# A change to a kernel

A Trainium2 kernel in Tile. Each change is traced through the code before it is run; then its result is given, and at the end why.

## The inputs

From the reference program:

~~~python
D_MODEL = 1024
BATCH = 1
SEQ = 2048
DEPTH = 1
CHUNK = 64
NORM_EPS = 1e-6
ATT_HEADS = 8
ATT_HEAD_DIM = 64
ATT_WIDTH = ATT_HEADS * ATT_HEAD_DIM
LEFT_CHUNKS = 8
BAND_CHUNKS = LEFT_CHUNKS + 1
MAX_REL_DIST = 256
N_REL = 2 * MAX_REL_DIST + 1
MLSTM_HEADS = 4
MLSTM_HEAD_DIM = 128
MLSTM_WIDTH = MLSTM_HEADS * MLSTM_HEAD_DIM
CONV_WIDTH = 4
D_FF = 4 * D_MODEL
IN_SIZES = (ATT_WIDTH, ATT_WIDTH, ATT_WIDTH,
            MLSTM_WIDTH, MLSTM_WIDTH, MLSTM_WIDTH, MLSTM_WIDTH,
            MLSTM_HEADS, MLSTM_HEADS,
            D_MODEL, D_MODEL)
D_IN = 3 * ATT_WIDTH + 4 * MLSTM_WIDTH + 2 * MLSTM_HEADS + 2 * D_MODEL
kernel_name = "hybrid_gated_chunkattn_mlstm_block"
_drawn_inputs = setup_inputs
def setup_inputs(seed: int = 0) -> dict:
    key = jax.random.key(seed)
    ks = jax.random.split(key, 16)
    f32 = jnp.float32
    nrm = lambda k, shape, scale: jax.random.normal(k, shape, f32) * scale
    return {
        "x": nrm(ks[0], (BATCH, SEQ, D_MODEL), 1.0),
        "mix_norm_g": 1.0 + nrm(ks[1], (DEPTH, D_MODEL), 0.02),
        "w_in": nrm(ks[2], (DEPTH, D_MODEL, D_IN), D_MODEL ** -0.5),
        "conv_w": nrm(ks[3], (DEPTH, CONV_WIDTH, 2 * MLSTM_WIDTH), CONV_WIDTH ** -0.5),
        "conv_b": nrm(ks[4], (DEPTH, 2 * MLSTM_WIDTH), 0.01),
        "b_igate": nrm(ks[5], (DEPTH, MLSTM_HEADS), 0.1),
        "b_fgate": 3.0 + 3.0 * jax.random.uniform(ks[6], (DEPTH, MLSTM_HEADS), f32),
        "rel_bias": nrm(ks[7], (DEPTH, ATT_HEADS, N_REL), 0.2),
        "mh_norm_g": 1.0 + nrm(ks[8], (DEPTH, MLSTM_WIDTH), 0.02),
        "w_att_proj": nrm(ks[9], (DEPTH, ATT_WIDTH, D_MODEL), ATT_WIDTH ** -0.5),
        "w_mlstm_proj": nrm(ks[10], (DEPTH, MLSTM_WIDTH, D_MODEL), MLSTM_WIDTH ** -0.5),
        "w_out": nrm(ks[11], (DEPTH, D_MODEL, D_MODEL), D_MODEL ** -0.5),
        "ffn_norm_g": 1.0 + nrm(ks[12], (DEPTH, D_MODEL), 0.02),
        "w_up": nrm(ks[13], (DEPTH, D_MODEL, D_FF), D_MODEL ** -0.5),
        "w_down": nrm(ks[14], (DEPTH, D_FF, D_MODEL), D_FF ** -0.5),
        "final_norm_g": 1.0 + nrm(ks[15], (D_MODEL,), 0.02),
    }
def setup_inputs(seed=0):
    import zlib
    import numpy as np
    out = dict(_drawn_inputs(seed))
    spreads = {}
    factors = {'mix_norm_g': 4.739,
     'conv_b': 64.0,
     'b_igate': 200.0,
     'rel_bias': 6.763,
     'mh_norm_g': 78.421,
     'ffn_norm_g': 11.096,
     'final_norm_g': 22.894}
    for name, (base, spread) in spreads.items():
        noise = np.random.default_rng([zlib.crc32(name.encode()), seed]).standard_normal(out[name].shape)
        drawn = base * np.exp(spread * noise) if base else spread * noise
        out[name] = __import__('jax').numpy.asarray(drawn.astype(out[name].dtype))
    for name, factor in factors.items():
        out[name] = (out[name] * factor).astype(out[name].dtype)
    return out
~~~

## The kernel

This version passes the check below. Parts that the changes do not touch are left out, as marked.

~~~python
import concourse.bass as bass
import concourse.tile as tile
from concourse import mybir
F32 = mybir.dt.float32
F32R = mybir.dt.float32r
BF16 = mybir.dt.bfloat16
AF = mybir.ActivationFunctionType
ALU = mybir.AluOpType
P = 128
D = 1024
S = 2048
T = 512
NB = S // T
NT = T // P
KT = D // P
AH, AD = 8, 64
MH = 4
FF = 4096
EPS = 1e-6
NEG = -1e30
C0 = 0.25 / 128.0 ** 0.5
C1 = 0.5 / 128.0 ** 0.5
NS = NB // 2
N_W = 44
N_G, N_O, N_F = 2, 2, 8
N_EARLY = 4
N_Q = N_G + N_O + 2 * N_F
PLACES = ("x", "y", "z", "x", "z", "x", "x")
class Event:
    def __init__(self):
        self.at = None
class Pool:
    def __init__(self, items):
        self.free = [((0.0, "sp"), n, i) for n, i in enumerate(items)]
        self.n = len(items)
class Banks(Pool):
    def __init__(self, items):
        super().__init__(items)
        self.want = 2
        self.held = 0
class Thread:
    def __init__(self, gen, prio, n, at):
        self.gen, self.prio, self.n, self.at = gen, prio, n, at
        self.req = None
class Flow:
    SLACK = 800.0
    LAT = dict(pe=dict(act=190.0, dve=190.0, pool=190.0),
               act=dict(pe=220.0, act=130.0, dve=130.0, pool=180.0),
               dve=dict(pe=220.0, act=130.0, dve=130.0, pool=155.0), pool=dict(pe=290.0, act=130.0, dve=60.0),
               sp=dict())
    def __init__(self):
        self.now = (0.0, "sp")
        self.clock = dict(pe=0.0, act=0.0, dve=0.0, pool=0.0, sp=0.0)
        self.ready, self.blocked = [], []
        self.count = 0
    def spawn(self, gen, prio=2):
        th = Thread(gen, prio, self.count, self.now)
        self.count += 1
        self._step(th, None)
    def set(self, ev):
        ev.at = self.now
    def put(self, pool, *items):
        for i in items:
            pool.free.append((self.now, pool.n, i))
            pool.n += 1
    def put_dense(self, pool, *items):
        self.put(pool, *items)
        pool.held -= len(items)
    def _grant(self, th):
        kind, r = th.req[0], th.req
        if kind == "wait":
            if any(e.at is None for e in r[1]):
                return False, None
            th.at = max([th.at] + [e.at for e in r[1]])
# ... lines 75 to 108 left out
    def run(self):
        while self.ready or self.blocked:
            moved = True
            while moved:
                moved = False
                for th in sorted(self.blocked, key=lambda x: (x.prio, x.n)):
                    ok, value = self._grant(th)
                    if ok:
# ... lines 117 to 119 left out
                        moved = True
            if not self.ready and not self.blocked:
                break
            if not self.ready:
                raise RuntimeError("no thread can go on")
            best = None
            for th in self.ready:
                t, frm = th.at
                for e in th.req[0].split("|"):
                    start = t + self.LAT[frm].get(e, 0.0)
                    if e == "pe" and th.prio < 5:
                        start += self.SLACK
                    key = (max(self.clock[e], start), th.prio, th.n)
                    if best is None or key < best[0]:
                        best = (key, th, e)
            (start, _, _), th, e = best
# ... lines 136 to 142 left out
def act_ns(n, ps=False, ap=0):
    return (51 if ps else 93) + 0.834 * n + 93 * ap
def dve_ns(n):
    return 70 + 1.042 * n
def dve2_ns(n):
    return 70 + 0.55 * n
class Layer:
    def __init__(self, tc, pool, psum, io):
        self.tc, self.nc, self.io = tc, tc.nc, io
        self.fl = Flow()
        self.make_tiles(pool, psum)
    def make_tiles(self, pool, psum):
        nc = self.nc
        f32 = lambda name, *shape: pool.tile([P, *shape], F32, name=name)
        f32r = lambda name, *shape: pool.tile([P, *shape], F32R, name=name)
        self.wsplit = Pool([f32r(f"wsp{i}", 2, 1024) for i in range(3)])
        self.wraw = Pool([f32(f"wraw{i}", 1024) for i in range(4)])
        self.rpool = Pool([f32r(f"r{i}", 2, T) for i in range(28)])
        self.bias = Pool([f32(f"bias{i}", 640) for i in range(2)])
        self.sc = Pool([(f32(f"sc{i}", 640), f32(f"scs{i}", 4)) for i in range(4)])
        self.temp = Pool([f32(f"tmp{i}", 516) for i in range(6)])
        self.ctx = Pool([f32(f"ctx{i}", 516) for i in range(16)])
        self.banks = Banks([psum.tile([P, 512], F32, name=f"bank{i}") for i in range(8)])
        self.const = f32("const", 2, P)
        self.ident, self.tri = self.const[:, 0], self.const[:, 1]
        self.ones = f32("ones", 2)
        self.identb = pool.tile([P, P], BF16, name="identb")
        self.maskb = pool.tile([P, 1, P], BF16, name="maskb")
        self.gw = f32r("gw", KT, 40)
        self.sel = f32("sel", 8)
        self.bif = f32("bif", NT, 8)
        self.cvw = f32("cvw", 8, 5)
        self.gcol = f32("gcol", 3, KT)
        self.ghead = f32("ghead", MH)
        self.half = f32("half", 4)
        self.hist = f32("hist", 8, 3)
        self.cst = [f32(f"cst{h}", 129) for h in range(MH)]
        self.mtt = f32r("mtt", T)
        self.nsel = f32r("nsel", 8)
        self.cum = [pool.tile([16, 192], F32, name=f"cum{i}") for i in range(2)]
        self.ms = f32("ms", NT + 1, MH)
        self.sm = {n: f32(f"g_{n}", 16) for n in
                   ("lf", "a", "e", "d", "s", "s2", "p", "bc", "bl", "u", "um", "ml", "mt")}
        self.gf = f32("g_gf", NT, 8)
        self.ex = f32("g_ex", 4, 16)
        self.hs = Pool([f32(f"hs{i}", 8, NT) for i in range(2)])
        self.rr = {n: f32(f"r_{n}", NT) for n in ("x", "z0", "z1")}
        self.mid = [f32(f"mid{i}", NT) for i in range(2)]
        self.mid2 = [f32(f"mie{i}", NT) for i in range(2)]
    def setup(self):
        nc, io = self.nc, self.io
        nc.vector.memset(self.half, -0.5)
        nc.vector.memset(self.ones, 1.0)
        yield "sp", 50
        nc.sync.dma_start(self.gcol, io["gcol"].rearrange("p (a b) -> p a b", a=3))
        self.fl.set(self.ev_gain)
        yield "wait", [self.blk[0]["xn"][3]]
        yield "sp", 700
        nc.sync.dma_start(self.const, io["consts"].rearrange("p (a b) -> p a b", a=2))
        self.fl.set(self.ev_const)
    def setup_late(self):
        nc, io, fl = self.nc, self.io, self.fl
        (raw,) = yield "get", self.temp, 1
        gwr = raw[:, :64].rearrange("p (a b) -> p a b", a=KT)
        yield "sp", 60, 2200
        nc.sync.dma_start(raw[:, :64], io["gw"])
        yield "dve", 300
        zero = raw[:, 64:384]
        nc.vector.memset(zero, 0.0)
        nc.vector.tensor_copy(self.gw.rearrange("p a b -> p (a b)"), zero)
        nc.vector.tensor_copy(self.gw[:, :, 0:8], gwr)
        nc.vector.tensor_sub(self.gw[:, :, 32:40], gwr, self.gw[:, :, 0:8].bitcast(F32))
        nc.vector.memset(raw[:, :512], 0.0)
        nc.vector.tensor_copy(self.mtt, raw[:, :512])
        fl.put(self.temp, raw)
        yield "sp", 300, 2200
        nc.sync.dma_start(self.sel, io["sel"])
        nc.sync.dma_start(self.bif[:, 0, 0:4], io["b_i"].to_broadcast([P, 4]))
        nc.sync.dma_start(self.bif[:, 0, 4:8], io["b_f"].to_broadcast([P, 4]))
        nc.sync.dma_start(self.cvw, io["cvw"].rearrange("p (a b) -> p a b", a=8))
        nc.sync.dma_start(self.ghead, io["ghead"])
        yield "dve", 1000
        nc.vector.tensor_copy(self.bif[:, 1:, :], self.bif[:, 0:1, :].to_broadcast([P, NT - 1, 8]))
        nc.vector.tensor_copy(self.identb, self.ident)
        nc.vector.tensor_scalar(self.maskb[:, 0], self.tri, 1.0, -NEG, op0=ALU.subtract, op1=ALU.mult)
        nc.vector.tensor_scalar(self.nsel, self.sel, -1.0, None, op0=ALU.mult)
        nc.vector.tensor_scalar(self.ghead, self.ghead, 0.5, None, op0=ALU.mult)
        nc.vector.memset(self.hist, 0.0)
        nc.vector.memset(self.ms, 0.0)
        for h in range(MH):
            nc.vector.memset(self.cst[h], 0.0)
        for i in range(2):
            nc.vector.memset(self.cum[i], -3e38)
    def loader(self):
        fl, io = self.fl, self.io
        i = 0
        for s in range(NS):
            for n in range(2 * N_W):
                (raw,) = yield "get", self.wraw, 1
                fl.spawn(self.split_w(i, io["w"][n % N_W], raw), 0)
                i += 1
            for q in range(N_Q):
                if s == 0 and q >= N_EARLY:
                    raws, evs = [], [Event() for _ in range(4)]
                    fl.spawn(self.quad_w(i, q, raws, evs), 0)
                    for n in range(4):
                        (raw,) = yield "get", self.wraw, 1
                        raws.append(raw)
                        fl.spawn(self.load_w(io["wf"][q, n], raw, evs[n]), 0)
                else:
                    if s == 0:
                        yield "wait", self.td_ev[q]
                    wf, td = io["wf"][q], self.td[q].ap()
                    for n, src in enumerate((wf[0], wf[2], td[0], td[1], wf[3], td[2], td[3])):
                        (raw,) = yield "get", self.wraw, 1
                        fl.spawn(self.split_w(i + n, src, raw), 0)
                i += 7
    def sum_w(self, q):
        fl, V = self.fl, self.nc.vector
        for h in range(2):
            got = yield "get", self.ctx, 4
            a, b, c, d = (x[:, :512] for x in got)
            wf, td = (t[:, :, h * 512:h * 512 + 512] for t in (self.io["wf"][q], self.td[q].ap()))
            kept = [Event() for _ in range(4)]
            for n, x in ((0, a), (1, c), (3, d), (2, b)):
                yield "sp", 900, 2000
                self.nc.sync.dma_start(x, wf[n])
            for n, dst, x, y in ((0, a, c, a), (2, c, d, c), (1, a, d, a), (3, b, b, a)):
                if n == 1:
                    yield "wait", [kept[0]]
                yield "dve", dve_ns(512)
                V.tensor_sub(dst, x, y)
                fl.spawn(self.store(td[n], dst, kept[n]), 1)
            yield "wait", kept
            fl.put(self.ctx, *got)
            fl.set(self.td_ev[q][h])
    def load_w(self, src, raw, ev):
        yield "sp", 1750, 2000
        self.nc.sync.dma_start(raw, src)
        self.fl.set(ev)
    def split_w(self, i, src, raw):
        yield "sp", 1750, 2000
        self.nc.sync.dma_start(raw, src)
        yield from self.split_now(i, raw)
        self.fl.put(self.wraw, raw)
    def slot_w(self, i):
        if i > 0:
            yield "wait", [self.wgot[i - 1]]
        (w,) = yield "get", self.wsplit, 1
        self.fl.set(self.wgot[i])
        return w
    def split_now(self, i, raw):
        fl, nc = self.fl, self.nc
        w = yield from self.slot_w(i)
        yield "act", act_ns(1024)
        nc.scalar.copy(w[:, 0], raw)
        yield "dve", dve_ns(1024)
        nc.vector.tensor_sub(w[:, 1], raw, w[:, 0].bitcast(F32))
        self.wtile[i] = w
        fl.set(self.wev[i])
    def quad_w(self, i, q, raws, evs):
        fl, V = self.fl, self.nc.vector
        spilt = [Event() for _ in range(4)]
        def keep(n, raw):
            yield "sp", 1750, 2000
            self.nc.sync.dma_start(self.td[q].ap()[n], raw)
            fl.set(spilt[n])
        yield "wait", [evs[0]]
        a = raws[0]
        yield from self.split_now(i, a)
        yield "wait", [evs[1]]
        b = raws[1]
        yield "dve", dve_ns(1024)
        V.tensor_sub(a, b, a)
        fl.spawn(keep(0, a), 1)
        yield "wait", [evs[2]]
        c = raws[2]
        yield from self.split_now(i + 1, c)
        yield from self.split_now(i + 2, a)
        yield "wait", [evs[3], spilt[0]]
        d = raws[3]
        yield "dve", dve_ns(1024)
        V.tensor_sub(a, d, a)
        fl.spawn(keep(1, a), 1)
        yield from self.split_now(i + 3, a)
        yield from self.split_now(i + 4, d)
        yield "dve", dve_ns(1024)
        V.tensor_sub(b, d, b)
        fl.put(self.wraw, d)
        fl.spawn(keep(2, b), 1)
# ... lines 333 to 343 left out
    def next_w(self):
        i = self.wi
        self.wi += 1
        yield "wait", [self.wev[i]]
        return self.wtile[i]
    def mm3(self, ps, lh, ll, rh, rl, first, last):
        mm = self.nc.tensor.matmul
        mm(ps, lh, rh, start=first, stop=False)
        mm(ps, lh, rl, start=False, stop=False)
        mm(ps, ll, rh, start=False, stop=last)
    def feature_tile(self, srcs, evs, parts=1):
        fl = self.fl
        w = yield from self.next_w()
        wv = w.rearrange("p a (k c) -> p a k c", k=KT)
        got = []
        n = KT // parts
        for k in range(KT):
            if k % n == 0:
                got += (yield "dense", self.banks, 1)
            if evs[k] is not None:
                yield "wait", [evs[k]]
            yield "pe", 681
# ... lines 366 to 369 left out
    def token_tiles(self, srcs, evs, after):
        fl = self.fl
        bank = [None] * NT
        nw = len(srcs) // 2
        for i in range(nw):
            w = yield from self.next_w()
            wv = w.rearrange("p a (k c) -> p a k c", k=2)
            for t in range(NT):
                if i == 0:
                    (bank[t],) = yield "dense", self.banks, 1
                for k in range(2):
                    g = 2 * i + k
                    if evs[g] is not None:
                        yield "wait", [evs[g]]
                    yield "pe", 681
# ... lines 385 to 390 left out
    def pair_tile(self, srcs, evs):
        fl = self.fl
# ... lines 393 to 395 left out
        for n in range(2):
            got += (yield "dense", self.banks, 1)
            for k in range(4):
                if evs[k] is not None:
                    yield "wait", [evs[k]]
                yield "pe", 681
# ... lines 402 to 404 left out
    def quad(self, A, aev, after, release):
        fl = self.fl
        bank, clear = {}, {}
        mm = self.nc.tensor.matmul
        for m, z in enumerate(PLACES):
            w = yield from self.next_w()
            wv = w.rearrange("p a (k n c) -> p a k n c", k=4, n=2)
            for n in range(2):
                new = (z, n) not in bank
                if new:
                    (bank[z, n],) = yield "get", self.banks, 1
# ... lines 416 to 418 left out
                for k in range(4):
                    if aev[m][k] is not None:
                        yield "wait", [aev[m][k]]
                    yield "pe", 681
                    a = A[m][k]
                    for x, y in ((0, 0), (0, 1), (1, 0)):
                        mm(ps, wv[:, x, k, n], a[:, y], start=new and k == 0 and x == y == 0,
                           stop=k == 3 and x == 1, skip_group_check=True)
                clear[z, n] = after(m, n, ps)
            fl.put(self.wsplit, w)
            if release:
                fl.put(self.rpool, *A[m])
    def dense(self):
        fl = self.fl
        none = [None] * KT
        for b in range(NB):
            s, B = b // 2, self.blk[b]
# ... lines 436 to 440 left out
            vs = xs if b > 0 else B["xg"]
            yield from self.token_tiles(vs, B["xn"], lambda t, bk: self.evac_v(b, t, bk))
            yield "wait", [self.ev_late]
            (bk,) = yield "get", self.banks, 1
            for k in range(KT):
                yield "pe", 433
                for j in range(2):
                    self.nc.tensor.matmul(bk[:40], self.gw[:, k], vs[k][:, j],
                                          start=k == 0 and j == 0, stop=k == KT - 1 and j == 1)
            fl.spawn(self.gates(b, bk), 1)
            yield from self.token_tiles(vs, none, lambda t, bk: self.evac_mv(b, t, bk))
# ... lines 452 to 465 left out
            if b % 2 == 1:
                G = self.operands()
# ... lines 468 to 483 left out
            O, U = self.operands(), self.operands()
# ... lines 485 to 497 left out
            for i in range(N_F):
                yield from self.quad(*U, self.after_up(s, i), release=i == N_F - 1)
                if i == N_F - 2:
                    D = [self.operands() for _ in range(4)]
# ... lines 502 to 508 left out
    def operands(self):
        return [[None] * 4 for _ in range(7)], [[Event() for _ in range(4)] for _ in range(7)]
    def norm_in(self, b):
        fl, nc = self.fl, self.nc
        B = self.blk[b]
        r = self.rr["x"]
        xt, ev = [], [Event() for _ in range(KT)]
        if b == 0:
            (tot,) = yield "get", self.ctx, 1
            xt = yield "get", self.ctx, KT
            B["xg"] = yield "get", self.rpool, KT
            B["xs"] = yield "get", self.rpool, KT
            fl.set(B["xs_ev"])
            for k in range(KT):
                fl.spawn(self.square_in(b, k, xt[k], tot, ev), 0)
        else:
            (slot,) = yield "get", self.sc, 1
            tot = slot[0]
            for k in range(KT):
                if k > 0:
                    (x,) = yield "get", self.sc, 1
                else:
                    x = slot
                yield "sp", 900, 2000
                nc.sync.dma_start(x[0][:, :T], self.io["xt"][b, k])
                yield "act", act_ns(T)
                nc.scalar.square(x[0][:, :T], x[0][:, :T])
                if k > 0:
                    yield "dve", dve_ns(T)
                    nc.vector.tensor_add(tot[:, :T], tot[:, :T], x[0][:, :T])
                    fl.put(self.sc, x)
                fl.set(ev[k])
        yield "wait", ev
        (bk,) = yield "get", self.banks, 1
        yield "pe", 900
        for t in range(NT):
            nc.tensor.matmul(bk[:, 2 * t:2 * t + 2], tot[:, t * P:(t + 1) * P], self.ones,
                             start=True, stop=True)
        if b == 0:
            fl.put(self.ctx, tot)
        else:
            fl.put(self.sc, slot)
        yield "dve", 75
        nc.vector.tensor_scalar(r, bk[:, :2 * NT].rearrange("p (t a) -> p t a", a=2)[:, :, 0], 1.0 / D, EPS,
                                op0=ALU.mult, op1=ALU.add)
        fl.put(self.banks, bk)
        yield "pool", 960
        nc.gpsimd.tensor_tensor(r, r, self.half, op=ALU.pow)
        if b == 0:
            fl.set(self.ev_r)
            yield "wait", [self.ev_const]
        if b % 2 == 1:
            yield "wait", [self.blk[b - 1]["xs_free"]]
        elif b > 0:
            yield "wait", [self.taken[b // 2 - 1]]
        (bk,) = yield "get", self.banks, 1
        yield "pe", 1080
        for t in range(NT):
            nc.tensor.matmul(bk[:, t * P:(t + 1) * P], r[:, t:t + 1].to_broadcast([P, P]), self.ident,
                             start=True, stop=True)
        done = [Event() for _ in range(KT)]
        for k in range(KT):
            if b > 0:
                (dst,) = yield "get", self.rpool, 1
                B["xs"].append(dst)
                (x,) = yield "get", self.sc, 1
                xt.append(x)
            fl.spawn(self.scale_in(b, k, xt[k], bk, B["xs"][k], done[k]), 2)
        if b > 0:
            fl.set(B["xs_ev"])
        yield "wait", done
        fl.put(self.banks, bk)
    def square_in(self, b, k, x, tot, ev):
        fl, nc = self.fl, self.nc
        dst, g = self.blk[b]["xg"][k], self.gcol[:, 0, k:k + 1]
        yield "sp", 900, 2000
        nc.sync.dma_start(x[:, :T], self.io["xt"][b, k])
        yield "wait", [self.ev_gain]
        yield "act", act_ns(T, ap=1)
        nc.scalar.mul(dst[:, 0], x[:, :T], g)
        yield "dve", dve_ns(574)
        nc.vector.scalar_tensor_tensor(dst[:, 1], x[:, :T], g, dst[:, 0].bitcast(F32), op0=ALU.mult,
                                       op1=ALU.subtract)
        fl.set(self.blk[b]["xn"][k])
        if k > 0:
            (tmp,) = yield "get", self.temp, 1
        else:
            tmp = tot
        yield "act", act_ns(T)
        nc.scalar.square(tmp[:, :T], x[:, :T])
        if k > 0:
            yield "wait", [ev[k - 1]]
            yield "dve", dve_ns(T)
            nc.vector.tensor_add(tot[:, :T], tot[:, :T], tmp[:, :T])
            fl.put(self.temp, tmp)
        fl.set(ev[k])
    def scale_in(self, b, k, slot, bk, dst, ev):
        fl, nc = self.fl, self.nc
        if b == 0:
            x = slot[:, :T]
        else:
            x = slot[0][:, :T]
            yield "sp", 900, 2000
            nc.sync.dma_start(x, self.io["xt"][b, k])
        yield "dve", dve_ns(574)
        nc.vector.scalar_tensor_tensor(x, x, self.gcol[:, 0, k:k + 1], bk, op0=ALU.mult, op1=ALU.mult)
        fl.set(ev)
        fl.spawn(self.store(self.xnd[b].ap()[k], x, self.xn_kept[b][k]), 2)
        yield from self.split(x, dst)
        fl.set(self.blk[b]["xn" if b > 0 else "xs_done"][k])
        yield "wait", [self.xn_kept[b][k]]
        fl.put(self.ctx if b == 0 else self.sc, slot)
    def split(self, src, dst, scale=1.0):
        yield "act", act_ns(T)
        if scale == 1.0:
            self.nc.scalar.copy(dst[:, 0], src)
        else:
            self.nc.scalar.mul(dst[:, 0], src, scale)
        yield "dve", dve_ns(T)
        if scale == 1.0:
            self.nc.vector.tensor_sub(dst[:, 1], src, dst[:, 0].bitcast(F32))
        else:
            self.nc.vector.scalar_tensor_tensor(dst[:, 1], src, scale, dst[:, 0].bitcast(F32),
                                                op0=ALU.mult, op1=ALU.subtract)
    def attention(self, b):
        fl, B = self.fl, self.blk[b]
        pt = yield "get", self.rpool, 3
        B["pt"] = Pool(pt)
        B["v"] = yield "get", self.rpool, 4
        fl.set(B["v_slots"])
        B["kq"] = {}
        for j in range(4):
            (B["mix"][j],) = yield "get", self.rpool, 1
            if b > 0:
                (vo,) = yield "get", self.rpool, 1
                yield "wait", self.blk[b - 1]["v_spilt"]
                yield "sp", 900, 2000
                src = self.vdram[b - 1].ap().bitcast(F32)[:, :, j * 256:j * 256 + 256]
                self.nc.sync.dma_start(vo.bitcast(F32).rearrange("p a (t c) -> p (a t) c", c=256),
                                       src.rearrange("t p c -> p t c"))
                B["vo"][j] = vo
            for i in range(2):
                h = 2 * j + i
                k, q = yield "get", self.rpool, 2
                B["kq"][h] = (k, q)
                fl.set(B["kq_ev"][h])
                fl.spawn(self.head(b, h), 1)
        fl.set(B["kq_all"])
        yield "wait", B["head_done"]
        fl.put(self.rpool, *pt)
        if b + 1 < NB:
            yield "wait", B["v_spilt"]
        fl.put(self.rpool, *B["v"])
    def evac_v(self, b, t, bk):
        fl, nc, B = self.fl, self.nc, self.blk[b]
        yield "wait", [B["v_slots"]]
        v = B["v"][t].rearrange("p a c -> p (a c)").rearrange("p (h a c) -> p h a c", h=AH, a=2)
        src = bk.rearrange("p (h c) -> p h c", h=AH)
        if b == 0:
            r = self.rr["x"][:, t:t + 1]
            yield "wait", [self.ev_r]
            yield "act", act_ns(512, True, 1)
            nc.scalar.mul(v[:, :, 0], src, r)
            yield "dve", dve_ns(574)
            nc.vector.scalar_tensor_tensor(v[:, :, 1], src, r, v[:, :, 0].bitcast(F32), op0=ALU.mult,
                                           op1=ALU.subtract)
        else:
            yield "act", act_ns(512, True)
            nc.scalar.copy(v[:, :, 0], src)
            yield "dve", dve_ns(512)
            nc.vector.tensor_sub(v[:, :, 1], src, v[:, :, 0].bitcast(F32))
        fl.put_dense(self.banks, bk)
        fl.set(B["v_ev"][t])
        if b + 1 < NB:
            yield "sp", 900, 2000
            nc.sync.dma_start(self.vdram[b].ap().bitcast(F32)[t],
                              B["v"][t].rearrange("p a c -> p (a c)").bitcast(F32))
            fl.set(B["v_spilt"][t])
    def evac_q(self, b, j, bk):
        fl, nc, B = self.fl, self.nc, self.blk[b]
# ... lines 689 to 704 left out
        fl, nc, B = self.fl, self.nc, self.blk[b]
# ... lines 706 to 718 left out
    def spill_k(self, b, h, k):
        yield "sp", 900, 2000
        self.nc.sync.dma_start(self.kdram[b].ap().bitcast(F32)[h], k[:, 1].bitcast(F32))
        self.fl.set(self.blk[b]["k_spilt"][h])
    def head(self, b, h):
        fl, nc, B = self.fl, self.nc, self.blk[b]
        k, q = B["kq"][h]
        if b > 0:
            yield "wait", [self.blk[b - 1]["k_spilt"][h]]
            yield "sp", 900, 2000
            nc.sync.dma_start(k[:, 0].bitcast(F32), self.kdram[b - 1].ap().bitcast(F32)[h])
        (bias,) = yield "get", self.bias, 1
        yield "sp", 1500, 2000
        rb = self.io["rb"]
        nc.sync.dma_start(bias, bass.AP(rb.tensor, h * 768, [[1, P], [1, 640]]))
        yield "pool", 180
# ... lines 735 to 751 left out
    def unit(self, b, h, u, k, q, bias, done):
        fl, nc, B = self.fl, self.nc, self.blk[b]
        sct = yield "get", self.sc, 2
        prob, evs = {}, []
        for n in range(2):
# ... lines 757 to 759 left out
            fl.spawn(self.scores(b, i, k, q, bias, sct[n], evs[n]), 1)
        first = {i: (4 if b == 0 else i) for i in prob}
        i0 = 2 * u
        cols = []
        for kt in range(min(first.values()), i0 + 6):
            use = [i for i in prob if first[i] <= kt <= i + 4]
            cols.append((kt, use))
        cols.sort(key=lambda c: (-len(c[1]), c[0]))
# ... lines 768 to 777 left out
        for pc, sl in zip(pieces, slots):
            pev.append(Event())
            fl.spawn(self.turn(pc, sl, prob, first, pev[-1]), 1)
        yield "wait", pev
        fl.put(self.sc, *sct)
# ... lines 783 to 819 left out
    def scores(self, b, i, k, q, bias, sct, ev):
        fl, nc = self.fl, self.nc
# ... lines 822 to 851 left out
        fl.set(ev)
    def turn(self, piece, slot, prob, first, ev):
        fl, nc = self.fl, self.nc
        (bk,) = yield "get", self.banks, 1
# ... lines 856 to 858 left out
        for kt, use in piece:
            for i in use:
                c = (kt - first[i]) * P
                nc.tensor.transpose(bk[:, o:o + P], prob[i][0][:, c:c + P], self.ident)
                o += P
# ... lines 864 to 869 left out
    def gates(self, b, bk):
        fl, nc, B, sm = self.fl, self.nc, self.blk[b], self.sm
        V = nc.vector
# ... lines 873 to 980 left out
    def recurrence(self, b):
        fl, B = self.fl, self.blk[b]
        B["mv"] = yield "get", self.ctx, NT
        fl.set(B["mv_slots"])
        for h in range(MH):
            B["ctx"][h] = yield "get", self.ctx, 6
            fl.set(B["ctx_ev"][h])
            fl.spawn(self.rec_head(b, h), 1)
        yield "wait", B["mix_ev"][4:]
        fl.put(self.ctx, *B["mv"])
    def evac_mv(self, b, t, bk):
        fl, nc, B = self.fl, self.nc, self.blk[b]
# ... lines 993 to 996 left out
        src = bk.rearrange("p (h c) -> p h c", h=MH)
# ... lines 998 to 1004 left out
    def evac_conv_q(self, b, h, bk):
        return self.evac_conv(b, h, 0, bk)
    def evac_conv_k(self, b, h, bk):
        return self.evac_conv(b, h, 1, bk)
    def evac_conv(self, b, h, which, bk):
        fl, nc, B = self.fl, self.nc, self.blk[b]
# ... lines 1011 to 1036 left out
    def evac_og(self, b, h, bk):
        fl, nc, B = self.fl, self.nc, self.blk[b]
        yield "wait", [B["ctx_ev"][h]]
        dst = B["ctx"][h][2][:, :512]
        yield "act", act_ns(512, True)
        nc.scalar.activation(dst, bk, AF.Tanh, scale=0.5)
        fl.put_dense(self.banks, bk)
        yield "pool", 670
        nc.gpsimd.tensor_scalar(dst, dst, 1.0, self.ghead[:, h:h + 1], op0=ALU.add, op1=ALU.mult)
        fl.set(B["og_ev"][h])
    def rec_head(self, b, h):
        fl, nc, B = self.fl, self.nc, self.blk[b]
# ... lines 1049 to 1134 left out
    def rec_out(self, n, bk, nd, hs, c, ev):
        fl, nc = self.fl, self.nc
        yield "act", act_ns(129, True, 1)
        nc.scalar.mul(nd, bk[:, 260:389], self.ex[:, 1, n:n + 1])
        yield "dve", dve_ns(129)
        nc.vector.tensor_add(nd, bk[:, 0:129], nd)
        fl.put(self.banks, bk)
        (tmp,) = yield "get", self.temp, 1
        yield "act", act_ns(128, False, 1)
        nc.scalar.activation(tmp[:, :P], nd[:, :P], AF.Square, accum_out=hs[:, 2, c:c + 1])
        fl.put(self.temp, tmp)
        fl.set(ev)
    def evac_ga(self, b, j, bk):
        fl, nc, B = self.fl, self.nc, self.blk[b]
        (g,) = yield "get", self.ctx, 1
        yield "act", act_ns(512, True)
        nc.scalar.activation(g[:, :512], bk, AF.Tanh, scale=0.5)
        fl.put_dense(self.banks, bk)
        B["ga"][j] = g
        fl.set(B["ga_ev"][j])
    def evac_att(self, b, j, bk):
        fl, nc, B = self.fl, self.nc, self.blk[b]
        yield "wait", [B["ga_ev"][j]]
        g = B["ga"][j]
        yield "dve", dve_ns(512)
        nc.vector.scalar_tensor_tensor(g[:, :512], g[:, :512], 1.0, bk, op0=ALU.add, op1=ALU.mult)
        fl.put_dense(self.banks, bk)
        fl.spawn(self.store(self.projd.ap()[2 * (b % 2), j], g[:, :512], self.proj_ev[b // 2][0][j, b % 2],
                            self.ctx, g), 1)
    def evac_rec(self, b, j, bk):
        fl = self.fl
        (t,) = yield "get", self.temp, 1
        yield "act", act_ns(512, True)
        self.nc.scalar.copy(t[:, :512], bk)
        fl.put_dense(self.banks, bk)
        kept = self.proj_ev[b // 2][1][j, b % 2]
        fl.spawn(self.store(self.projd.ap()[2 * (b % 2) + 1, j], t[:, :512], kept), 1)
        yield "wait", [kept]
        fl.put(self.temp, t)
    def take_xn(self, s, k, A, aev):
        fl, V = self.fl, self.nc.vector
        got = yield "get", self.ctx, 5
        a11, a12, a21, a22, s1 = (x[:, :512] for x in got)
        for b, j, a in ((0, k, a11), (0, 4 + k, a12), (1, k, a21), (1, 4 + k, a22)):
            yield "wait", [self.xn_kept[2 * s + b][j]]
            yield "sp", 900, 2000
            self.nc.sync.dma_start(a, self.xnd[2 * s + b].ap()[j])
        done = []
        for m, dst, x, y in ((0, a11, None, None), (1, a12, None, None), (2, s1, a21, a22), (5, a21, a11, a21),
# ... lines 1184 to 1186 left out
            if m == 4:
                yield "wait", [aev[1][k]]
            if x is not None:
                yield "dve", dve_ns(512)
                (V.tensor_add if m == 2 else V.tensor_sub)(dst, x, y)
# ... lines 1192 to 1195 left out
    def take_split(self, src, m, k, A, aev, scale=1.0):
        (r,) = yield "get", self.rpool, 1
        A[m][k] = r
        yield from self.split(src, r, scale)
        self.fl.set(aev[m][k])
    def combine(self, finish):
        fl, nc = self.fl, self.nc
        held = [{}, {}]
        ev = [{n: Event() for n in ("p1", "p5", "u2")} for _ in range(2)]
        def copied(n, name, ps, clear):
            (t,) = yield "get", self.ctx, 1
            held[n][name] = t
            yield "act", act_ns(512, True)
            nc.scalar.copy(t[:, :512], ps)
            fl.set(clear)
            fl.set(ev[n][name])
        def summed(n, name, to, ps, clear):
            yield "wait", [ev[n][name]]
            t = held[n][name]
            yield "dve", dve_ns(512)
            nc.vector.tensor_add(t[:, :512], ps, t[:, :512])
            if clear is None:
                fl.put(self.banks, ps)
            else:
                fl.set(clear)
            yield from finish(n, to, t, None)
        def last(n, ps):
            (t,) = yield "get", self.ctx, 1
            yield from finish(n, "a21", t, ps)
# ... lines 1225 to 1242 left out
    def spread(self, tiles, evs, k, dst, out, to=None, scale=1.0):
        fl, V = self.fl, self.nc.vector
        def send(m, x):
            if to is None:
                fl.spawn(self.store(dst[m, k], x, out[m][k]), 1)
            else:
                fl.spawn(self.take_split(x, m, k, *to, scale), 1)
# ... lines 1250 to 1272 left out
        send(6, a22)
        ready = out if to is None else to[1]
        yield "wait", [ready[m][k] for m in range(7)]
        fl.put(self.temp, *got)
        fl.put(self.ctx, *tiles.values())
    def after_gate(self, s, q, O):
        fl, nc = self.fl, self.nc
# ... lines 1280 to 1284 left out
        def finish(n, which, t, ps):
# ... lines 1286 to 1288 left out
            yield "act", act_ns(512)
            nc.scalar.activation(t5, t5 if ps is None else ps, AF.Tanh, scale=0.5)
            if ps is not None:
                fl.put(self.banks, ps)
            yield "wait", [self.proj_ev[s][x][j, h] for x in range(2)]
            got = yield "get", self.temp, 2
            m, y = (x[:, :512] for x in got)
            for x, to in ((1, m), (0, y)):
                yield "sp", 900, 2000
                nc.sync.dma_start(to, self.projd.ap()[2 * h + x, j])
            yield "dve", dve_ns(512)
# ... lines 1300 to 1306 left out
    def after_out(self, s, q, U):
        fl, nc = self.fl, self.nc
        V = nc.vector
        where = dict(a11=(0, 0), a12=(1, 0), a22=(1, 1), a21=(0, 1))
        xt = [{w: None for w in where} for _ in range(2)]
        ev = [{w: Event() for w in where} for _ in range(2)]
        first = [{w: Event() for w in where} for _ in range(2)]
        ht = [{}, {}]
        hev = [{w: Event() for w in where} for _ in range(2)]
        def load():
            for w in ("a11", "a22", "a12", "a21"):
                for n in range(2):
                    hi, h = where[w]
                    (x,) = yield "get", self.ctx, 1
                    xt[n][w] = x
                    yield "sp", 900, 2000
                    nc.sync.dma_start(x[:, :512], self.io["xt"][2 * s + h, 4 * hi + 2 * q + n])
                    fl.set(ev[n][w])
        fl.spawn(load(), 1)
        for n in range(2):
            fl.spawn(self.spread(ht[n], hev[n], 2 * q + n, self.hd.ap(), self.h_ev[s], U if q else None), 1)
        def add(n, w, done, ps, clear):
            yield "wait", [ev[n][w]]
            if done and w != "a21":
                yield "wait", [first[n][w]]
            t = xt[n][w][:, :512]
            yield "dve", dve_ns(512)
            V.tensor_add(t, ps, t)
            if clear is None:
                fl.put(self.banks, ps)
            else:
                fl.set(clear)
            if not done:
                fl.set(first[n][w])
                return
            yield from self.x2_tile(s, where[w][1], 4 * where[w][0] + 2 * q + n, xt[n][w], ht[n], w, hev[n][w])
        def after(m, n, ps):
            clear = None if m in (1, 4, 6) else Event()
            w, done = (("a11", False), ("a11", True), ("a22", False), ("a12", False), ("a12", True), ("a22", True),
                       ("a21", True))[m]
            fl.spawn(add(n, w, done, ps, clear), 1)
            return clear
        return after
    def x2_tile(self, s, h, j, x, ht, w, hev):
        fl, nc = self.fl, self.nc
        B = self.blk[2 * s + h]
# ... lines 1353 to 1360 left out
        tot = self.tots[h][:, :512]
        if not B["sums"]:
            B["sums"].append(B["x2"][j])
            yield "act", act_ns(512)
# ... lines 1365 to 1376 left out
    def store(self, dst, src, ev, pool=None, item=None):
        yield "sp", 900, 2000
        self.nc.sync.dma_start(dst, src)
        self.fl.set(ev)
        if pool is not None:
            self.fl.put(pool, item)
    def norm_mid(self, s, h):
        fl, nc, B = self.fl, self.nc, self.blk[2 * s + h]
# ... lines 1385 to 1400 left out
    def take_u(self, s, D):
        for c in range(4):
            yield from self.take(self.ud.ap()[c], self.u_ev[s][c], 1.0, range(4), *D[c])
        self.fl.set(self.taken[s])
    def take(self, src, evs, scale, ks, A, aev):
        fl = self.fl
        for m in range(7):
            for k in ks:
                yield "wait", [evs[m][k]]
                (x,) = yield "get", self.sc, 1
                loaded = Event()
                fl.spawn(self.store(x[0][:, :512], src[m, k], loaded), 1)
                (r,) = yield "get", self.rpool, 1
                A[m][k] = r
                fl.spawn(self.take1(x, r, scale, loaded, aev[m][k]), 1)
    def take1(self, x, r, scale, loaded, ev):
        yield "wait", [loaded]
        yield from self.split(x[0][:, :512], r, scale)
        self.fl.put(self.sc, x)
        self.fl.set(ev)
    def after_up(self, s, i):
        fl, nc = self.fl, self.nc
# ... lines 1423 to 1427 left out
        def finish(n, which, t, ps):
            t5 = t[:, :512]
            yield "act", act_ns(512)
            nc.scalar.activation(t5, t5 if ps is None else ps, AF.Relu)
            if ps is not None:
                fl.put(self.banks, ps)
            yield "act", act_ns(512)
            nc.scalar.square(t5, t5)
            ut[n][which] = t
            fl.set(uev[n][which])
        return self.combine(finish)
    def residual(self, s):
        fl, nc = self.fl, self.nc
# ... lines 1441 to 1459 left out
    def residual1(self, s, j, h, bk, x, done):
        V = self.nc.vector
        x5 = x[:, :512]
        yield "sp", 900, 2000
        self.nc.sync.dma_start(x5, self.x2d[2 * s + h].ap()[j])
        yield "dve", dve_ns(512)
# ... lines 1466 to 1473 left out
    def after_down(self, s, c, q):
        fl, nc = self.fl, self.nc
        acc, ready = self.acc[s], self.acc_ev[s]
        def add(m, n, ps, clear):
            j = 2 * q + n + (4 if m in (2, 3, 4, 5) else 0)
            h = 1 if m in (2, 5, 6) else 0
            if c == 0 and m in (0, 2, 3, 6):
                (acc[j, h],) = yield "get", self.ctx, 1
                a = acc[j, h][:, :512]
# ... lines 1483 to 1485 left out
            else:
# ... lines 1487 to 1489 left out
                nc.vector.tensor_add(a, ps, a)
            if clear is None:
                fl.put(self.banks, ps)
            else:
                fl.set(clear)
            if c == 3 and m in (1, 4, 5, 6):
                fl.set(self.acc_done[s][j, h])
        def after(m, n, ps):
            clear = None if m in (1, 4, 6) else Event()
            fl.spawn(add(m, n, ps, clear), 1)
            return clear
        return after
    def final(self, s):
        fl, nc = self.fl, self.nc
        E = lambda n: [Event() for _ in range(n)]
        tots = yield "get", self.bias, 2
        summed, scaled = [E(8), E(8)], [E(8), E(8)]
        first = [[], []]
        for q in range(2):
            for n in range(2):
                for h, j in ((0, 2 * q + n), (0, 4 + 2 * q + n), (1, 4 + 2 * q + n), (1, 2 * q + n)):
                    fl.spawn(self.final1(s, j, h, tots[h][:, :512], first[h], summed[h], scaled[h]), 2)
        sent = []
        for h in range(2):
            ready = Event()
            fl.spawn(self.final_scale(s, h, tots[h], summed[h], ready), 1)
            for t in range(NT):
                for g in range(2):
                    sent.append(Event())
                    fl.spawn(self.final_out(s, h, t, g, scaled[h][4 * g:4 * g + 4], ready, sent[-1]), 2)
        yield "wait", sent
        fl.put(self.ctx, *self.acc[s].values())
    def final1(self, s, j, h, tot, first, summed, scaled):
        fl, nc = self.fl, self.nc
        yield "wait", [self.acc_done[s][j, h], self.res_ev[s][j, h]]
        a = self.acc[s][j, h][:, :512]
        first.append(summed[j])
        if len(first) == 1:
            yield "act", act_ns(512)
            nc.scalar.square(tot, a)
        else:
            (sq,) = yield "get", self.temp, 1
            yield "act", act_ns(512)
            nc.scalar.square(sq[:, :512], a)
            yield "wait", [first[0]]
            yield "dve", dve_ns(512)
            nc.vector.tensor_add(tot, tot, sq[:, :512])
# ... lines 1537 to 1541 left out
    def final_scale(self, s, h, slot, summed, ready):
        fl, nc = self.fl, self.nc
# ... lines 1544 to 1556 left out
        yield "pool", 960
        nc.gpsimd.tensor_tensor(r, r, self.half, op=ALU.pow)
        fl.set(ready)
    def final_out(self, s, h, t, g, scaled, ready, sent):
        fl, nc = self.fl, self.nc
        yield "wait", scaled
        (bk,) = yield "get", self.banks, 1
        yield "pe", 107 * 4
        for i in range(4):
            nc.tensor.transpose(bk[:, i * P:(i + 1) * P], self.acc[s][4 * g + i, h][:, t * P:(t + 1) * P],
                                self.ident)
        yield "wait", [ready]
        (o,) = yield "get", self.temp, 1
        e = yield "act|dve", 650
        r = self.rr[f"z{h}"][:, t:t + 1]
        if e == "act":
            nc.scalar.mul(o[:, :512], bk, r)
        else:
            nc.vector.tensor_scalar(o[:, :512], bk, r, None, op0=ALU.mult)
        fl.put(self.banks, bk)
        row = (2 * s + h) * T + t * P
        yield "sp", 900, 2000
        nc.sync.dma_start(self.io["out"][row:row + P, g * 512:g * 512 + 512], o[:, :512])
        fl.put(self.temp, o)
        fl.set(sent)
    def late(self):
        yield from self.setup_late()
        self.fl.set(self.ev_late)
    def build(self):
        fl, nc = self.fl, self.nc
        E = lambda n: [Event() for _ in range(n)]
        self.kdram = [nc.dram_tensor(f"kspill{b}", (AH, P, T), F32R, kind="Internal") for b in range(NB - 1)]
        self.vdram = [nc.dram_tensor(f"vspill{b}", (NT, P, D), F32R, kind="Internal") for b in range(NB - 1)]
        f32d = lambda name, *shape: nc.dram_tensor(name, shape, F32, kind="Internal")
        self.td = [f32d(f"wsum{q}", 4, P, 1024) for q in range(N_Q)]
        self.x2d = [f32d(f"x2_{b}", KT, P, T) for b in range(NB)]
        self.xnd = [f32d(f"xn{b}", KT, P, T) for b in range(NB)]
        self.projd = f32d("proj", 4, KT, P, T)
        self.yd, self.hd = f32d("y", 7, 4, P, T), f32d("hn", 7, 4, P, T)
        self.ud = f32d("u", 4, 7, 4, P, T)
        self.wi = 0
        self.wtile = {}
        self.wev = E(NS * (2 * N_W + 7 * N_Q))
        self.td_ev = [E(2) for _ in range(N_EARLY)]
        self.wgot = E(len(self.wev))
        self.xn_kept = [E(KT) for _ in range(NB)]
        self.ev_late, self.ev_r, self.ev_gain, self.ev_const = (Event() for _ in range(4))
        self.u_ev = [[[E(4) for _ in range(7)] for _ in range(4)] for _ in range(NS)]
        self.y_ev, self.h_ev = ([[E(4) for _ in range(7)] for _ in range(NS)] for _ in range(2))
        self.taken = E(NS)
        jh = lambda: {(j, h): Event() for j in range(KT) for h in range(2)}
        self.proj_ev = [[jh(), jh()] for _ in range(NS)]
        self.acc = [{} for _ in range(NS)]
        self.acc_ev, self.acc_done, self.res_ev = [jh(), jh()], [jh(), jh()], [jh(), jh()]
        self.blk = []
        for b in range(NB):
            self.blk.append(dict(
                xs=[], xg=[], xs_ev=Event(), xn=E(KT), xs_done=E(KT), x2=E(KT), sums=[], v_slots=Event(), v_ev=E(NT), v_spilt=E(NT),
                kq_ev=E(AH), q_ev=E(AH), k_ev=E(AH), k_spilt=E(AH), kq_all=Event(), head_done=E(AH),
                gates=Event(), mv_slots=Event(), mv_ev=E(NT), ctx={}, ctx_ev=E(MH), qk_ev=E(2 * MH), og_ev=E(MH),
                mix=[None] * 8, mix_ev=E(8), ga={}, ga_ev=E(8), xs_free=Event(), mid=Event(), vo={}, heads_left=[2] * 4))
        fl.spawn(self.setup(), 0)
        fl.spawn(self.norm_in(0), 0)
        fl.spawn(self.loader(), 0)
        fl.spawn(self.late(), 0)
        fl.spawn(self.dense(), 5)
        fl.run()
_X = dict(q=0, k=512, v=1024, mq=1536, mk=2048, mv=2560, mo=3072, i=3584, f=3588, ga=3592, gm=4616)
def _layout(np, p):
    w_in = p["w_in"][0]
    w_att, w_ml, w_out = p["w_att_proj"][0], p["w_mlstm_proj"][0], p["w_out"][0]
    w_up, w_down = p["w_up"][0], p["w_down"][0]
    def feat(w, c):
        return w[:, c:c + P].reshape(-1, P, P).transpose(1, 0, 2).reshape(P, -1)
    def tok(w, kp, c):
        return w[kp * 256:kp * 256 + 256, c:c + 512].reshape(2, P, 512).transpose(1, 0, 2).reshape(P, 1024)
    tiles = [tok(w_in, i, _X["v"]) for i in range(4)]
    tiles += [tok(w_in, i, _X["mv"]) for i in range(4)]
    for j in range(4):
        tiles += [feat(w_in, _X[n] + j * P) for n in ("q", "k", "mq", "mk", "mo")]
    tiles += [feat(w_in, _X["ga"] + j * P) for j in range(8)]
    for w in (w_att, w_ml):
        tiles += [w[:, j * 256:j * 256 + 256].reshape(4, P, 256).transpose(1, 0, 2).reshape(P, 1024)
                  for j in range(4)]
    def quad(w, k0, c0):
        w = w.reshape(-1, P, w.shape[1] // P, P)
        return np.stack([w[k:k + 4, :, c:c + 2].transpose(1, 0, 2, 3).reshape(P, 1024)
                         for k in (k0, k0 + 4) for c in (c0, c0 + 4)])
    quads = [quad(w, 0, 2 * q) for w in (w_in[:, _X["gm"]:_X["gm"] + D], w_out) for q in range(2)]
    quads += [quad(w_up, 0, 8 * c + 2 * q) for c in range(4) for q in range(2)]
    quads += [quad(w_down, 8 * c, 2 * q) for c in range(4) for q in range(2)]
    x = p["x"][0]
    eye = np.eye(P, dtype=np.float32)
# ... lines 1650 to 1655 left out
    return dict(
        w=np.stack(tiles),
        wf=np.stack(quads),
        x=x,
        xt=x.reshape(NB, T, KT, P).transpose(0, 2, 3, 1),
        gw=w_in[:, _X["i"]:_X["i"] + 8].reshape(KT, P, 8).transpose(1, 0, 2).reshape(P, 64),
        consts=np.concatenate([eye, np.triu(np.ones((P, P), np.float32))], axis=1),
        sel=sel,
# ... lines 1664 to 1670 left out
def kernel(**inputs):
# ... lines 1672 to 1677 left out
    io = {k[3:]: nc.dram_tensor(k, a.shape, mybir.dt.from_np(a.dtype), kind="ExternalInput").ap()
          for k, a in arrays.items()}
    io["out"] = nc.dram_tensor("out_x", (S, D), F32, kind="ExternalOutput").ap()
    with tile.TileContext(nc) as tc:
        with tc.tile_pool(name="sb", bufs=1) as pool, \
                tc.tile_pool(name="ps", bufs=1, space=bass.MemoryType.PSUM) as psum:
            Layer(tc, pool, psum, io).build()
    r = run_bass_kernel_spmd(nc, [arrays], core_ids=[0])
    return r.results[0]["out_x"].reshape(1, S, D)
~~~

## The check

Each version is built for the chip and then run in the instruction-level simulator with its race detector on. The run must end, and the outputs must be finite and agree with the reference within bounds. A version can fail by a data race, a semaphore race, a deadlock, NaN or inf, wrong values, a read of memory that it has not written, or a refusal by the build. The simulator fills memory that was never written with NaN and refuses most reads of bytes that still belong to an earlier tile. Tile gives a tile its slot at its first write; tiles of one tag take their slots in the order in which the code first writes them, while other ready work may be reordered; a deadlock over slots is found when the kernel is built. The race detector takes semaphore waits and drains, with what follows from them, as order. Queue order serves between TensorE's matmuls and transposes, except in the row-tile case below; on another engine it does not order a compute instruction's write after an earlier compute instruction's read, whatever the distance. It also counts as data races, when nothing orders them, two engines on one PSUM bank and 32-partition quadrant, reads included; two matmuls from different row tiles of one tiling mode into one bank and quadrant; and two Pool instructions in which different Q7 cores both read or both write the same 16 partitions, the cores being counted from each operand's start partition. A wait on an engine's compute instruction covers its earlier compute instructions. Most reads of SBUF or PSUM bytes last written under another tensor's name are refused, padding included.

## Change 1, to the kernel above

~~~diff
--- before.py
+++ after.py
@@ -196,12 +196,13 @@
         yield "sp", 50
         nc.sync.dma_start(self.gcol, io["gcol"].rearrange("p (a b) -> p a b", a=3))
         self.fl.set(self.ev_gain)
-        yield "wait", [self.blk[0]["xn"][3]]
-        yield "sp", 700
+        yield "wait", [self.w_sent[2]]
+        yield "sp", 700, 2000
         nc.sync.dma_start(self.const, io["consts"].rearrange("p (a b) -> p a b", a=2))
         self.fl.set(self.ev_const)
     def setup_late(self):
         nc, io, fl = self.nc, self.io, self.fl
+        yield "wait", [self.x_sent[6], self.ev_const]
         (raw,) = yield "get", self.temp, 1
         gwr = raw[:, :64].rearrange("p (a b) -> p a b", a=KT)
         yield "sp", 60, 2200
@@ -239,7 +240,10 @@
         for s in range(NS):
             for n in range(2 * N_W):
                 (raw,) = yield "get", self.wraw, 1
-                fl.spawn(self.split_w(i, io["w"][n % N_W], raw), 0)
+                first = s == 0 and n < KT // 2
+                if first:
+                    yield "wait", [self.x_sent[2 * n]]
+                fl.spawn(self.split_w(i, io["w"][n % N_W], raw, self.w_sent[n] if first else None), 0)
                 i += 1
             for q in range(N_Q):
                 if s == 0 and q >= N_EARLY:
@@ -280,9 +284,11 @@
         yield "sp", 1750, 2000
         self.nc.sync.dma_start(raw, src)
         self.fl.set(ev)
-    def split_w(self, i, src, raw):
+    def split_w(self, i, src, raw, sent=None):
         yield "sp", 1750, 2000
         self.nc.sync.dma_start(raw, src)
+        if sent is not None:
+            self.fl.set(sent)
         yield from self.split_now(i, raw)
         self.fl.put(self.wraw, raw)
     def slot_w(self, i):
@@ -581,8 +587,11 @@
     def square_in(self, b, k, x, tot, ev):
         fl, nc = self.fl, self.nc
         dst, g = self.blk[b]["xg"][k], self.gcol[:, 0, k:k + 1]
+        if k > 0:
+            yield "wait", [self.w_sent[(k - 1) // 2]]
         yield "sp", 900, 2000
         nc.sync.dma_start(x[:, :T], self.io["xt"][b, k])
+        fl.set(self.x_sent[k])
         yield "wait", [self.ev_gain]
         yield "act", act_ns(T, ap=1)
         nc.scalar.mul(dst[:, 0], x[:, :T], g)
@@ -637,6 +646,8 @@
         B["v"] = yield "get", self.rpool, 4
         fl.set(B["v_slots"])
         B["kq"] = {}
+        if b == 0:
+            yield "wait", [self.ev_late]
         for j in range(4):
             (B["mix"][j],) = yield "get", self.rpool, 1
             if b > 0:
@@ -1600,6 +1611,7 @@
         self.td_ev = [E(2) for _ in range(N_EARLY)]
         self.wgot = E(len(self.wev))
         self.xn_kept = [E(KT) for _ in range(NB)]
+        self.x_sent, self.w_sent = E(KT), E(KT // 2)
         self.ev_late, self.ev_r, self.ev_gain, self.ev_const = (Event() for _ in range(4))
         self.u_ev = [[[E(4) for _ in range(7)] for _ in range(4)] for _ in range(NS)]
         self.y_ev, self.h_ev = ([[E(4) for _ in range(7)] for _ in range(NS)] for _ in range(2))
~~~

### Trace

1. The diff, hunk by hunk.
   - `setup`: the wait on `self.blk[0]["xn"][3]` becomes `self.w_sent[2]`, and the DMA of `self.const` gets a third field, 2000.
   - `setup_late`: waits for `x_sent[6]` and `ev_const` before taking a `temp`.
   - `loader`: for s = 0 and n = 0..3, waits for `x_sent[2n]` after taking a `wraw`, and passes `w_sent[n]` on.
   - `split_w`: takes `sent` and sets it after its DMA.
   - `square_in`: k > 0 waits for `w_sent[(k-1)//2]`, and `x_sent[k]` is set after the DMA.
   - `attention`: for b = 0, waits for `ev_late` before the j loop.
   - `build`: creates `x_sent` (8 events) and `w_sent` (4 events).
   - No tile, shape, bank, tag or DRAM tensor is added.

2. What an `Event` is. `Event` and `Flow` are Python objects that run while the kernel is traced. `_grant` refuses a wait while `any(e.at is None ...)`, and `run` raises "no thread can go on" when nothing is ready. No hardware semaphore comes from them. They decide the order in which instructions are traced, and Tile derives its waits from that order. The faults therefore possible include a cycle among the events, and a read traced before the write it needs.

3. Do the names exist before first use? `self.x_sent, self.w_sent = E(KT), E(KT // 2)` comes before every `fl.spawn` in `build`. Largest indices: `x_sent[7]` of 8; `w_sent[(7-1)//2] = w_sent[3]` of 4; in the loader n = 3 gives `x_sent[6]`. All are in range. The other caller, `self.split_w(i + n, src, raw)`, leaves `sent` at None, and the test skips it.

4. Does the interleaving close into a cycle? By hand:
   - `square_in` k = 0 has no new wait: DMA, then set x_sent[0].
   - Loader n = 0 waits for x_sent[0]; `split_w` 0 sends its DMA and sets w_sent[0].
   - k = 1 and 2 need w_sent[0]; they set x_sent[1] and x_sent[2].
   - n = 1 needs x_sent[2]; sets w_sent[1]. k = 3 and 4 follow.
   - n = 2 needs x_sent[4]; sets w_sent[2]. k = 5 and 6 follow.
   - n = 3 needs x_sent[6]; sets w_sent[3]. k = 7 follows.
   Each event needs only earlier ones, so the events by themselves form a chain without a cycle.

5. Can a pool block this chain? Loader trips 0..3 each take one of the 4 `wraw` tiles, all free at the start. `wsplit` has only 3 tiles, so could weight 3 stick? `split_w` sets `sent` right after `dma_start`, before `split_now` asks for a slot, so w_sent[3] does not depend on `dense` returning a `wsplit`. The x tiles come from `xt = yield "get", self.ctx, KT`, all 8 granted before any `square_in` is spawned: 1 + 8 of 16 `ctx`, and 16 of 28 `rpool`. Nothing in the chain is held up.

6. What about `temp`, with 6 tiles, where `late` now arrives during the squares? `late` may hold one, leaving 5 for the 7 squares with k > 0. A square holding one waits for `ev[k - 1]`. Could k = 3..7 hold all five while k = 1 has none? k = 1 and 2 are sent first, and `run` picks the earliest start with ties by priority and thread number, which grow with k; `_grant` is tried in `(prio, n)` order. k = 1 therefore asks no later than its successors. `late` itself, once it has its tile, takes only "sp" and "dve" steps before `fl.put(self.temp, raw)`. No hold-and-wait arises. Part of `_grant` is unseen, but the printed sort order carries this.

7. `ev_const` and the setup wait. `setup` sets `ev_gain` before its new wait, so the squares' wait on `ev_gain` is met. w_sent[2] comes by step 4, so `const` is loaded and `ev_const` set. Readers of `const` include `norm_in(0)`, which still has `yield "wait", [self.ev_const]` before its broadcast matmul. `setup_late` reads `self.ident` and `self.tri` for `identb` and `maskb`; it now waits for `ev_const` explicitly, so those reads are traced after the DMA. `half` and `ones` are memset before the first yield of `setup`, the first thread spawned. The removed wait on `xn[3]` guarded no bytes: `const` is a tile that nothing else writes.

8. Is the three-field `yield "sp", 700, 2000` legal? The same form stands in `yield "sp", 900, 2000` and in many others. Lines of `_step` are left out, but the form is in use. Only modelled time changes.

9. Later `late`: who reads its tiles? `gw` and `bif` serve the gate matmul and `gates`; `dense` waits for `[self.ev_late]` before that matmul. `mtt`, `ms`, `cum` and `nsel` have readers in unseen lines of the gate and recurrence paths; the printed order puts the `gates` spawn after `ev_late`. `evac_og` reads `ghead`, and evacuates a projection that `dense` makes after that wait; `cvw` and `hist` belong to the convolution, likewise later. `identb` and `maskb` have no reader on the printed lines: `head` has pool work in left-out lines that might read `const` or the mask. That could have been a read before a write once `late` moved, but the added wait in `attention` stands before `fl.spawn(self.head(b, h), 1)`, so all heads of block 0 are traced after `setup_late`. Later blocks come after that.

10. Does the `attention` wait make a deadlock? `ev_late` needs x_sent[6], ev_const and a `temp`, none of which comes from attention or `dense`. Attention already holds 3 + 4 `rpool` tiles, making 23 of 28, and `late` needs none. `v_slots` is set before the wait, so `evac_v` goes on. Events set after the loop, such as `kq_all`, are only delayed. `norm_in(1)` could take `rpool` tiles in the gap, but it first waits for `xs_free` of block 0, which is later. Part of `dense` is left out; whatever it waits on there, `late` does not wait on `dense`.

11. Memory order on the device. Every moved instruction goes through Tile's tiles, which track reads and writes in trace order. The Trainium skill's page on DMA says that only a completion semaphore orders dependent DMAs; here the SBUF consumers of each DMA follow it in the trace, so Tile supplies that wait. The reused `temp` tile in `setup_late` is written before each read: 64 columns by DMA, then `zero` of 320 = 8 × 40. Values and operands are unchanged.

12. Weighing. The changes reorder the early DMAs and tighten some waits. The riskiest accesses are the heads' possible reads of `late`'s tiles in left-out lines, which `yield "wait", [self.ev_late]` in `attention` would close; the riskiest cycle is w3 against `wsplit`, closed by setting `sent` before `split_now`. No fault is left on the printed lines. The forecast is that the version passes, with the unseen scheduler lines as the remaining doubt.

Verdict before the run: it passes the check (chance of passing: 92 in 100).

### Result

The version passed the check.

## Why change 1 passed

A near version read memory that it had not written, or went out of bounds:

~~~text
RuntimeError: Attempt to read data for sbuf tensor const_136 (id: 73) accessed memory that's uninitialized
~~~

From that version to this one:

~~~diff
--- before.py
+++ after.py
@@ -197,10 +197,11 @@
         nc.sync.dma_start(self.gcol, io["gcol"].rearrange("p (a b) -> p a b", a=3))
         self.fl.set(self.ev_gain)
-        yield "wait", [self.blk[0]["xn"][3]]
-        yield "sp", 700
+        yield "wait", [self.w_sent[2]]
+        yield "sp", 700, 2000
         nc.sync.dma_start(self.const, io["consts"].rearrange("p (a b) -> p a b", a=2))
         self.fl.set(self.ev_const)
     def setup_late(self):
         nc, io, fl = self.nc, self.io, self.fl
+        yield "wait", [self.x_sent[6], self.ev_const]
         (raw,) = yield "get", self.temp, 1
         gwr = raw[:, :64].rearrange("p (a b) -> p a b", a=KT)
@@ -646,4 +647,6 @@
         fl.set(B["v_slots"])
         B["kq"] = {}
+        if b == 0:
+            yield "wait", [self.ev_late]
         for j in range(4):
             (B["mix"][j],) = yield "get", self.rpool, 1
~~~

The weak place is `self.const`, read in `setup_late` by `nc.vector.tensor_copy(self.identb, self.ident)` and by the `maskb` line through `self.tri`. Tile takes dependencies from the order in which the code issues instructions, so a read issued before the DMA into `const` gets no wait on it. That order is decided by the `Event` and `Flow` objects.

The near version already gated the x loads behind `w_sent`, but `setup` still waited for `self.blk[0]["xn"][3]`, which the gating makes later. Its `setup_late` waited for neither `x_sent[6]` nor `ev_const`. Its vector work could therefore be issued before the load, and the run stopped on `const_136` as uninitialized. The message names the tensor, not the reader; the copy into `identb` is the likely one.

Here `yield "wait", [self.x_sent[6], self.ev_const]` puts both reads after `self.fl.set(self.ev_const)`, which follows the DMA. `norm_in` has its own wait on `ev_const`. In the starting kernel no printed event tied `setup_late` to `const`; the likely protection was that ungated x loads let `xn[3]` come early in the modelled time.

The rule that a read of unwritten memory is refused comes from the check and the message; the order comes from the code.

On a chip. No chip run of this version is shown, and a pass in the simulator leaves that open.

The trace in hindsight. The forecast was right. Step 7 decided it: it named the reads of `self.ident` and `self.tri` in `setup_late` and the explicit wait on `ev_const`. Step 12 called the heads' reads the riskiest, while the near run shows that the read of `const` was the one that broke. Step 9 rested on left-out lines: what `head` reads, where `mtt`, `ms`, `cum` and `nsel` are used, and the place of the projections in `dense`. Step 6 rested partly on `_grant`, and step 10 on `dense`. The pass settles that the event chain, the `temp` pool and the attention wait do not lock. It does not show whether the attention wait was needed; no run that lacks only that wait is shown.

To carry over. When a change delays a load in a generator-scheduled Tile kernel, list every reader of the loaded tile and check that each waits on the event set after that load, rather than on modelled time that happened to place it first.
